# A change to a kernel

A Trainium2 kernel in Tile for eight cores. Each change is traced through the code before it is run; then its result is given, and at the end why.

## The inputs

From the reference program:

~~~python
D_MODEL = 2048
BATCH = 1
SEQ = 256
DEPTH = 1
CHUNK = 64
D_MIX = D_MODEL
GMLP_HEADS = 8
GMLP_HEAD_DIM = 128
GMLP_WIDTH = GMLP_HEADS * GMLP_HEAD_DIM
GMLP_BLOCK = 128
MLA_HEADS = 8
MLA_NOPE = 128
MLA_ROPE = 64
MLA_QK = MLA_NOPE + MLA_ROPE
MLA_V = 128
MLA_WIDTH = MLA_HEADS * MLA_V
MLA_Q_RANK = 512
MLA_KV_RANK = 256
ROPE_THETA = 10000.0
Q_BLOCK = 128
PEER_HEADS = 8
PEER_N_KEYS = 128
PEER_N_EXPERTS = PEER_N_KEYS * PEER_N_KEYS
PEER_D_KEY = 256
PEER_D_HALF = PEER_D_KEY // 2
PEER_TOPK = 16
PEER_TOKEN_BLOCK = 128
RMS_EPS = 1e-6
IN_COLS = 2 * GMLP_WIDTH + MLA_Q_RANK + MLA_KV_RANK + MLA_ROPE
SPLIT_POINTS = (2 * GMLP_WIDTH, 2 * GMLP_WIDTH + MLA_Q_RANK, 2 * GMLP_WIDTH + MLA_Q_RANK + MLA_KV_RANK)
kernel_name = "hybrid_gmlp_mla_peer_block"
_drawn_inputs = setup_float32
def setup_float32(seed: int = 0) -> dict:
    key = jax.random.key(0)
    ks = jax.random.split(key, 18)
    f32 = jnp.float32
    nrm = lambda k, shape, scale: jax.random.normal(k, shape, f32) * scale
    gain = lambda k, n: 1.0 + 0.05 * jax.random.normal(k, (DEPTH, n), f32)
    return {
        "x": nrm(ks[0], (BATCH, SEQ, D_MODEL), 1.0),
        "norm_mix_g": gain(ks[1], D_MODEL),
        "w_in": nrm(ks[2], (DEPTH, D_MODEL, IN_COLS), D_MODEL ** -0.5),
        "gmlp_vnorm_g": gain(ks[3], GMLP_WIDTH),
        "gmlp_ws": nrm(ks[4], (DEPTH, GMLP_HEADS, GMLP_BLOCK, GMLP_BLOCK), GMLP_BLOCK ** -0.5),
        "gmlp_bs": 1.0 + nrm(ks[5], (DEPTH, GMLP_HEADS, GMLP_BLOCK), 0.1),
        "mla_qnorm_g": gain(ks[6], MLA_Q_RANK),
        "mla_w_uq": nrm(ks[7], (DEPTH, MLA_Q_RANK, MLA_HEADS * MLA_QK), MLA_Q_RANK ** -0.5),
        "mla_kvnorm_g": gain(ks[8], MLA_KV_RANK),
        "mla_w_ukv": nrm(ks[9], (DEPTH, MLA_KV_RANK, MLA_HEADS * (MLA_NOPE + MLA_V)), MLA_KV_RANK ** -0.5),
        "mla_qk_q_g": gain(ks[10], MLA_QK),
        "mla_qk_k_g": gain(ks[11], MLA_QK),
        "w_out": nrm(ks[12], (DEPTH, D_MIX, D_MODEL), D_MIX ** -0.5),
        "norm_ffn_g": gain(ks[13], D_MODEL),
        "peer_w_q": nrm(ks[14], (DEPTH, D_MODEL, PEER_HEADS * PEER_D_KEY), D_MODEL ** -0.5),
        "peer_subkeys": nrm(ks[15], (DEPTH, PEER_HEADS, 2, PEER_N_KEYS, PEER_D_HALF), PEER_D_HALF ** -0.5),
        "peer_u": nrm(ks[16], (DEPTH, PEER_N_EXPERTS, D_MODEL), D_MODEL ** -0.5),
        "peer_v": nrm(ks[17], (DEPTH, PEER_N_EXPERTS, D_MODEL), PEER_HEADS ** -0.5),
    }
def setup_float32(seed=0):
    import zlib
    import numpy as np
    out = dict(_drawn_inputs(seed))
    spreads = {}
    factors = {'mla_qnorm_g': 4.453,
     'mla_kvnorm_g': 4.081,
     'mla_qk_q_g': 4.693,
     'mla_qk_k_g': 4.761,
     'gmlp_vnorm_g': 8.0,
     'gmlp_bs': 3.117,
     'norm_ffn_g': 3.927}
    for name, (base, spread) in spreads.items():
        noise = np.random.default_rng([zlib.crc32(name.encode()), seed]).standard_normal(out[name].shape)
        drawn = base * np.exp(spread * noise) if base else spread * noise
        out[name] = __import__('jax').numpy.asarray(drawn.astype(out[name].dtype))
    for name, factor in factors.items():
        out[name] = (out[name] * factor).astype(out[name].dtype)
    return out
def setup_inputs():
    return {k: jnp.asarray(v).astype(jnp.bfloat16) for k, v in setup_float32(0).items()}
~~~

## The kernel

This version passes the check below. Parts that the changes do not touch are left out, as marked.

~~~python
import numpy as np
import ml_dtypes
import concourse.bass as bass
from concourse import mybir
AL = mybir.AluOpType
AF = mybir.ActivationFunctionType
AX = mybir.AxisListType
BF = mybir.dt.bfloat16
F32 = mybir.dt.float32
U32 = mybir.dt.uint32
C8 = ("core_a", "core_b", "hbm")
EPS = 1e-6
_bf16 = ml_dtypes.bfloat16
def input_shard_spec():
    return {
        "w_out": (None, None, C8),
        "peer_w_q": (None, None, C8),
        "mla_w_uq": (None, None, C8),
        "mla_w_ukv": (None, None, C8),
        "gmlp_ws": (None, C8, None, None),
        "gmlp_bs": (None, C8, None),
        "gmlp_vnorm_g": (None, C8),
# ... lines 23 to 33 left out
    for tt in range(2):
# ... lines 35 to 44 left out
def kernel(tc, ins, outs):
    nc = tc.nc
    out = outs[0]
    mm = nc.tensor.matmul
    tr = nc.tensor.transpose
    V, S, G, Q = nc.vector, nc.scalar, nc.gpsimd, nc.sync
    ET = mybir.EngineType
    import contextlib
    with contextlib.ExitStack() as es:
        P = es.enter_context(tc.sbuf_pool(name="sb", bufs=1))
        PT = es.enter_context(tc.psum_pool(name="pt", bufs=2))
        PP = es.enter_context(tc.psum_pool(name="pp", bufs=4))
        es.enter_context(nc.allow_non_contiguous_dma("small gains"))
        VR = es.enter_context(tc.sbuf_pool(name="vr", bufs=1))
        UR = es.enter_context(tc.sbuf_pool(name="ur", bufs=1))
        top = [36 * 1024, 28 * 1024, 20 * 1024, 0]
        def sb(shape, dt, name, **k):
            return P.tile(shape, dt, name=name, **k)
        def va(shape, dt, name, off=None):
            n = int(np.prod(shape[1:])) * (4 if dt in (F32, U32) else 2)
            n = (n + 31) // 32 * 32
            if off is None:
                z = int(name in ("pr", "prb", "x2T", "sq", "PTs", "qkT")) or 2 * int(name in ("qkR", "krr", "t1", "t2", "qkb")) or 3 * int(name in ("ctb", "stb", "u1", "uT", "krs", "t3", "t4", "bsB", "vm", "gB"))
                off = top[z]
                top[z] += n
                assert top[0] <= 56 * 1024 and top[1] <= 36 * 1024 and top[2] <= 28 * 1024 and top[3] <= 8192, (name, top)
            return VR.tile(shape, dt, name=name, offset=off)
        def ur(shape, dt, name, slot):
            return UR.tile(shape, dt, name=name, offset=slot * 4096)
        def pt():
            return PT.tile([128, 1024], BF, name="ptt", tag="ptt")
        def pp():
            return PP.tile([128, 512], F32, name="ppt", tag="ppt")
        def pu():
            return PT.tile([128, 512], F32, name="put", tag="put")
        def after(inst, prev):
            tc.add_manual_dep(
                inst.ins, prev.ins.name,
                mybir.DependencyInfo(mybir.DependencyClass.Sync, mybir.DependencyReason.DATA), reason="load order",
            )
# ... lines 85 to 89 left out
        ident = sb([128, 128], BF, "ident")
# ... lines 91 to 97 left out
        onesF = sb([128, 128], F32, "onesF")
# ... lines 99 to 109 left out
        ioC = sb([128, 128, 16], BF, "ioC")
        def rpow(dst, src, n):
            G.tensor_tensor(out=dst, in0=src, in1=mhalf[0 : src.shape[0], 0:n], op=AL.pow)
        T = [sb([128, 8, 256], BF, f"T{i}") for i in range(4)]
        stC = sb([8, 256], F32, "stC")
        stV = sb([8, 256], F32, "stV")
        x2A = [sb([128, 8, 256], BF, f"x2A{m}") for m in range(2)]
        st2A = sb([8, 256], F32, "st2A")
        R4 = [sb([128, 48], BF, f"R4_{i}") for i in range(2)]
        cAll, mixA, mixB = T[0], T[1], T[2]
        Gr = [T[0], T[1]]
        RS = [T[2], T[3]]
        shared = [*T, stC, stV, *x2A, st2A, *R4]
        cc = es.enter_context(
            tc.collective(replica_groups=[list(range(8))], shared_outs=[t[:] for t in shared], sems=16)
        )
        sems = list(cc.sems)
        es.enter_context(tc.manual_schedule())
        def bcast(dst, src, **pat):
            s = sems.pop(0)
            inc = cc.remote_dma_broadcast_einops(dst, src, remote_sem=s, **pat)
            cc.wait_inc(s, inc, acquire=[dst])
        x_sb = va([128, 2, 2048], BF, "x_sb", 0)
        xin = ins["x"]
        for tt in range(2):
            Q.dma_start(out=x_sb[:, tt, :], in_=xin[0, tt * 128 : tt * 128 + 128, :])
        gmix = va([128, 16], BF, "gmix")
        S.dma_start(out=gmix[:], in_=ins["norm_mix_g"][0, :].rearrange("(p k) -> p k", k=16))
        S.dma_start(out=grow[0:4, :], in_=ins["mla_qnorm_g"][0, :].rearrange("(k p) -> k p", p=128))
        S.dma_start(out=grow[4:6, :], in_=ins["mla_kvnorm_g"][0, :].rearrange("(k p) -> k p", p=128))
        S.dma_start(out=grow[6:8, 0:64], in_=ins["mla_kvnorm_g"][0, 192:256].partition_broadcast(2))
        pid = Q.partition_id()
        win = va([128, 16, 384], BF, "win", 8192)
        w_in = ins["w_in"]
        def wcols(off):
            return w_in[0, :, bass.ds(off, 128)].rearrange("(p k) c -> p k c", k=16)
# ... lines 146 to 148 left out
        Q.dma_start(out=win[:, 0:8, 256:384], in_=wc[:, 0:8, :])
        Q.dma_start(out=win[:, 8:16, 256:384], in_=wc[:, 8:16, :])
        oh8 = va([8, 1], BF, "oh8")
        own = sb([128, 8], BF, "own")
        eye8 = nc.inline_tensor(np.eye(8, dtype=_bf16), name="eye8")
        Q.dma_start(out=oh8[:], in_=eye8[:, bass.ds(pid, 1)])
        Q.dma_start(out=win[:, :, 128:256], in_=wcols(1024 + pid * 128))
        wuq = va([128, 4, 192], BF, "wuq")
        Q.dma_start(out=wuq[:], in_=ins["mla_w_uq"][0, :, :].rearrange("(k p) c -> p k c", p=128))
        wukv = va([128, 2, 256], BF, "wukv")
        Q.dma_start(out=wukv[:], in_=ins["mla_w_ukv"][0, :, :].rearrange("(k p) c -> p k c", p=128))
        cst = va([128, 260], F32, "cst")
        ctab = nc.inline_tensor(_consts(), name="ctab")
        Q.dma_start(out=cst[:], in_=ctab[:])
        brow = va([1, 2, 128], BF, "brow")
        Q.dma_start(out=brow[:, 0, :], in_=ins["gmlp_vnorm_g"][0:1, :])
        Q.dma_start(out=brow[:, 1, :], in_=ins["gmlp_bs"][0, 0:1, :])
        grw = va([1, 2, 192], BF, "grw")
        Q.dma_start(out=grw[:, 0, :], in_=ins["mla_qk_q_g"][0:1, :])
        Q.dma_start(out=grw[:, 1, :], in_=ins["mla_qk_k_g"][0:1, :])
        ws_sb = va([128, 128], BF, "ws_sb")
        Q.dma_start(out=ws_sb[:], in_=ins["gmlp_ws"][0, 0, :, :])
        gate1 = []
        gate1.append(Q.dma_start(out=win[:, :, 0:128], in_=wcols(pid * 128)))
        gate1.append(Q.dma_start(out=own[:], in_=eye8[bass.ds(pid, 1), :].to_broadcast([128, 8])))
        gffn = sb([128, 2], BF, "gffn")
        gate1.append(Q.dma_start(out=gffn[:], in_=ins["norm_ffn_g"][0, :].rearrange("(p m) -> p m", m=2)))
        sk = va([128, 2, 128], BF, "sk")
        gate1.append(Q.dma_start(out=sk[:], in_=ins["peer_subkeys"][0, 0, :, :, :].rearrange("h n d -> n h d")))
        wout = va([128, 16, 256], BF, "wout", 57344)
        woutr = ins["w_out"][0, :, :].rearrange("(k p) c -> p k c", p=128)
        gate1.append(Q.dma_start(out=wout[:, 8:16, :], in_=woutr[:, 8:16, :]))
        xc = va([128, 2, 256], BF, "xc")
        gate1.append(Q.dma_start(out=xc[:], in_=xin[0, :, bass.ds(pid * 256, 256)].rearrange("(a p) c -> p a c", p=128)))
        gate2 = [Q.dma_start(out=wout[:, 0:8, :], in_=woutr[:, 0:8, :])]
        UT = [None] * 16
        ust = [None] * 16
        Vt = [None] * 16
        wq = sb([128, 8, 2, 256], BF, "wq")
        def load_u(i):
            ust[i] = P.tile([128, 2048], BF, name="ust", tag="ust", bufs=3)
            return Q.dma_start(out=ust[i][:], in_=ins["peer_u"][0, i * 128 : i * 128 + 128, :])
        def trans_u(i, engines):
            UT[i] = ur([128, 16, 128], BF, f"UT{i}", i)
            for h in range(2):
                p = pt()
                for kk in range(8):
                    k = h * 8 + kk
                    R, m = k // 2, k % 2
                    tr(p[:, kk * 128 : kk * 128 + 128], ust[i][:, R * 256 + m : R * 256 + 256 : 2], ident[:])
                dst, src = UT[i][:, h * 8 : h * 8 + 8, :], p[:].rearrange("p (a b) -> p a b", a=8)
                if engines[h] == "v":
                    V.tensor_copy(dst, src)
                else:
                    S.copy(dst, src)
        def load_wq():
            return Q.dma_start(out=wq[:], in_=ins["peer_w_q"][0, :, :].rearrange("(r p m) c -> p r m c", p=128, m=2))
        def load_v(i):
            Vt[i] = VR.tile([128, 2048], BF, name=f"V{i}", offset=i * 4096)
            return Q.dma_start(out=Vt[i][:], in_=ins["peer_v"][0, i * 128 : i * 128 + 128, :])
        for i in range(3):
            lu2 = load_u(i)
            gate2.append(lu2)
        def warm(n):
            wrm = pp()
            for _ in range(n):
                mm(wrm[:, 0:512], lhsT=wz[:, 0:128], rhs=wz[:], start=True, stop=True)
        warm(8)
        ssx = va([128, 2], F32, "ssx")
        junk = va([128, 2048], BF, "junk", 28672)
        for tt in range(2):
# ... lines 220 to 223 left out
        V.tensor_scalar(out=gm1[:], in0=gmix[:], scalar1=-1.0, scalar2=None, op0=AL.add)
        xT = va([128, 16, 256], BF, "xT", 20480)
        for tt in range(2):
# ... lines 227 to 232 left out
        V.tensor_scalar(out=ssx[:], in0=ssx[:], scalar1=EPS, scalar2=None, op0=AL.add)
        rpow(rx[:], ssx[:], 2)
        xg = ur([128, 16, 256], BF, "xg", 14)
# ... lines 236 to 246 left out
        rxB = va([128, 256], F32, "rxB")
# ... lines 248 to 259 left out
        V.scalar_tensor_tensor(out=cT[:], in0=pc[:, 0:256], scalar=gcol[:, 0:1], in1=rxB[:], op0=AL.mult, op1=AL.mult)
        bcast(cAll[:], cT[:], repeat="R p t -> S p R t")
        c1 = va([128, 256], F32, "c1")
        V.tensor_tensor(out=c1[:], in0=pc[:, 0:256], in1=rxB[:], op=AL.mult)
        sqc = va([128, 256], BF, "sqc")
        V.tensor_tensor(out=sqc[:], in0=c1[:], in1=c1[:], op=AL.mult)
# ... lines 266 to 290 left out
        V.scalar_tensor_tensor(out=gqc[:], in0=gcol[:, 2:3], scalar=192 ** -0.5, in1=gcol[:, 3:4], op0=AL.mult, op1=AL.mult)
# ... lines 292 to 303 left out
        for tt in range(2):
# ... lines 305 to 309 left out
        for tt in range(2):
            S.activation(v_sb[:, tt, :], pv[:, tt * 128 : tt * 128 + 128], AF.Gelu_apprx_tanh, scale=rx[:, tt : tt + 1])
        for tt in range(2):
# ... lines 313 to 316 left out
        def rope(dst, src, w, t1, t2):
            for h in range(2):
                V.tensor_tensor(out=t2[:, :, h * 32 : h * 32 + 32], in0=src[:, :, 32 - 32 * h : 64 - 32 * h], in1=stb[:, w, :, h, :], op=AL.mult)
            V.tensor_tensor(out=t1[:], in0=src, in1=ctb[:, w, :, :], op=AL.mult)
            V.tensor_tensor(out=dst, in0=t1[:], in1=t2[:], op=AL.add)
# ... lines 322 to 325 left out
        for tt in range(2):
            mm(pms[:, 128 + tt * 4 : 130 + tt * 4], lhsT=stC[:, tt * 128 : tt * 128 + 128], rhs=cst[0:8, 256:258], start=True, stop=True)
        for tt in range(2):
            mm(pms[:, tt * 64 : tt * 64 + 64], lhsT=cAll[64:128, 6, tt * 128 : tt * 128 + 128], rhs=ident[64:128, 64:128], start=True, stop=True)
        for tt in range(2):
            for k in range(2):
                mm(pkv[:, tt * 256 : tt * 256 + 256], lhsT=cAll[:, 4 + k, tt * 128 : tt * 128 + 128], rhs=wukv[:, k, :], start=k == 0, stop=k == 1)
        for tt in range(2):
            for k in range(4):
                mm(pq[:, tt * 192 : tt * 192 + 192], lhsT=cAll[:, k, tt * 128 : tt * 128 + 128], rhs=wuq[:, k, :], start=k == 0, stop=k == 3)
        psv = pp()
        for tt in range(2):
            mm(psv[0:1, tt * 128 : tt * 128 + 128], lhsT=st[:, tt : tt + 1], rhs=identF[:], start=True, stop=True)
        warm(3)
        M3 = va([128, 2, 2], F32, "M3")
        V.tensor_scalar(out=M3[:], in0=pms[:, 128:136].rearrange("p (a b) -> p a b", a=2)[:, :, 0:2], scalar1=EPS, scalar2=None, op0=AL.add)
        rkv = va([128, 2], F32, "rkv")
        rpow(rkv[:], M3[:, :, 1], 2)
# ... lines 344 to 348 left out
        ss = va([128, 3, 2], F32, "ss")
# ... lines 350 to 355 left out
        for tt in range(2):
            S.activation(jq2[:], pkv[:, tt * 256 : tt * 256 + 128], AF.Square, accum_out=ss[:, 1, tt : tt + 1])
        rope(krr[:], krs[:], 1, t1, t2)
        for tt in range(2):
# ... lines 360 to 373 left out
        V.tensor_tensor(out=ss[:, 1, :], in0=ss[:, 1, :], in1=Mi[:], op=AL.mult)
        V.tensor_tensor(out=ss[:, 1, :], in0=ss[:, 1, :], in1=ss[:, 2, :], op=AL.add)
        V.tensor_scalar(out=ss[:, 1, :], in0=ss[:, 1, :], scalar1=1.0 / 192, scalar2=EPS, op0=AL.mult, op1=AL.add)
        ak = va([128, 2], F32, "ak")
        rpow(ak[:], ss[:, 1, :], 2)
        for tt in range(2):
# ... lines 380 to 384 left out
        V.tensor_tensor(out=a2k[:], in0=ak[:], in1=rkv[:], op=AL.mult)
        for tt in range(2):
            S.activation(qkb[:, tt, 1, 0:128], pkv[:, tt * 256 : tt * 256 + 128], AF.Copy, scale=a2k[:, tt : tt + 1])
            V.tensor_scalar(out=qkb[:, tt, 1, 128:192], in0=krr[:, tt, :], scalar1=ak[:, tt : tt + 1], scalar2=None, op0=AL.mult)
        V.tensor_scalar(out=ss[:, 2, :], in0=M3[:, :, 0], scalar1=EPS, scalar2=None, op0=AL.mult)
        V.scalar_tensor_tensor(out=ss[:, 0, :], in0=ss[:, 0, :], scalar=1.0 / 192, in1=ss[:, 2, :], op0=AL.mult, op1=AL.add)
# ... lines 391 to 394 left out
        for tt in range(2):
            tr(pT[:, tt * 128 : tt * 128 + 128], qkb[:, tt, 1, 0:128], ident[:])
        for tt in range(2):
# ... lines 398 to 402 left out
        for tt in range(2):
            tr(pT2[:, tt * 128 : tt * 128 + 128], qkb[:, tt, 0, 0:128], ident[:])
        for tt in range(2):
            tr(pT2[0:64, 256 + tt * 128 : 384 + tt * 128], qkb[:, tt, 0, 128:192], ident[:])
        V.tensor_scalar(out=qkT[:, 0, :], in0=pT2[:, 0:256], scalar1=gqc[:], scalar2=None, op0=AL.mult)
        V.tensor_copy(qkR[:, 1, :], pT[0:64, 256:512])
        V.tensor_copy(qkR[:, 0, :], pT2[0:64, 256:512])
        for tt in range(2):
            S.activation(vm[:, tt, :], pkv[:, tt * 256 + 128 : tt * 256 + 256], AF.Copy, scale=rkv[:, tt : tt + 1])
        def gmlp_a():
            pr3 = pp()
            for tt in range(2):
                mm(pr3[:, 256 + tt : 257 + tt], lhsT=stV[:, tt * 128 : tt * 128 + 128], rhs=cst[0:8, 258:259], start=True, stop=True)
            msv = va([128, 2], F32, "msv")
            V.tensor_scalar(out=msv[:], in0=pr3[:, 256:258], scalar1=EPS, scalar2=None, op0=AL.add)
            rv = va([128, 2], F32, "rv")
            rpow(rv[:], msv[:], 2)
            return pr3, rv
        vs = va([128, 2, 128], BF, "vs")
        av = va([128, 2, 128], F32, "av")
        def gmlp_v(rv):
            for tt in range(2):
                V.tensor_scalar(out=vs[:, tt, :], in0=v_sb[:, tt, :], scalar1=rv[:, tt : tt + 1], scalar2=None, op0=AL.mult)
        def gmlp_s(pr3):
            for tt in range(2):
                mm(pr3[:, tt * 128 : tt * 128 + 128], lhsT=vs[:, tt, :], rhs=wsT[:], start=True, stop=True)
        def gmlp_b(pr3):
            V.scalar_tensor_tensor(
                out=av[:], in0=pr3[:, 0:256].rearrange("p (a b) -> p a b", a=2), scalar=gcol[:, 1:2],
                in1=bsB[:].unsqueeze(1).to_broadcast([128, 2, 128]), op0=AL.mult, op1=AL.add,
            )
        pu_ = pp()
        def u_part(b):
            for k in range(b * 8, b * 8 + 8):
                mm(pu_[:, 0:256], lhsT=win[:, k, 0:128], rhs=xg[:, k, :], start=k == 0, stop=k == 15)
        def gmlp_u():
            u1 = va([128, 256], F32, "u1")
            V.tensor_tensor(out=u1[:], in0=pu_[:, 0:256], in1=rxB[:], op=AL.mult)
            uT = va([128, 256], BF, "uT")
            S.activation(uT[:], u1[:], AF.Gelu_apprx_tanh)
            return uT
        def gmlp_c(av, uT):
            aT = va([128, 256], BF, "aT")
            ga1 = V.tensor_tensor(out=aT[:], in0=av[:].rearrange("p a b -> p (a b)"), in1=uT[:], op=AL.mult)
            after(lu2, ga1)
            bcast(mixA[:], aT[:], repeat="R p t -> S p R t")
        PTs = va([128, 3, 128], BF, "PTs")
        smx = va([128, 2], F32, "smx")
# ... lines 451 to 453 left out
        ga = gmlp_a()
        pS = [pu(), pu()]
        for tt in range(2):
# ... lines 457 to 461 left out
        for tt in range(2):
            n = 128 * (tt + 1)
            V.tensor_reduce(out=smx[:, tt : tt + 1], in_=pS[tt][:, 0:n], axis=AX.X, op=AL.max, negate=True)
            V.tensor_tensor(out=smx[:, tt : tt + 1], in0=smx[:, tt : tt + 1], in1=a2q[:, tt : tt + 1], op=AL.mult)
            S.activation(pr[:, tt, 0:n], pS[tt][:, 0:n], AF.Exp, bias=smx[:, tt : tt + 1], scale=a2q[:, tt : tt + 1], accum_out=ssm[:, tt : tt + 1])
        u_part(0)
        u_part(1)
        pPT = pt()
        pb2 = pp()
        for tt in range(2):
            n = 128 * (tt + 1)
            q0 = tt * 128
            V.reciprocal(ssm[:, tt : tt + 1], ssm[:, tt : tt + 1])
            V.tensor_scalar(out=prb[:, tt, 0:n], in0=pr[:, tt, 0:n], scalar1=ssm[:, tt : tt + 1], scalar2=None, op0=AL.mult)
        gmlp_v(ga[1])
        uT = gmlp_u()
        for tt in range(2):
            for b in range(tt + 1):
                s = tt + b
                tr(pPT[:, s * 128 : s * 128 + 128], prb[:, tt, b * 128 : b * 128 + 128], ident[:])
        gmlp_s(ga[0])
        for tt in range(2):
            n = 128 * (tt + 1)
            q0 = tt * 128
            V.tensor_copy(PTs[:, tt : tt + tt + 1, :], pPT[:, tt * 128 : tt * 128 + n].rearrange("p (a b) -> p a b", b=128))
            for b in range(tt + 1):
                mm(pb2[:, q0 : q0 + 128], lhsT=vm[:, b, :], rhs=PTs[:, tt + b, :], start=b == 0, stop=b == tt)
        bT = va([128, 256], BF, "bT")
        V.tensor_copy(bT[:], pb2[:, 0:256])
        bcast(mixB[:], bT[:], repeat="R p t -> S p R t")
        gmlp_b(ga[0])
        gmlp_c(av, uT)
        G.iota(io16[:], [[0, 16], [1, 16]], base=0, channel_multiplier=0, allow_small_or_imprecise_dtypes=True)
        G.iota(ioC[:], [[1, 128], [0, 16]], base=0, channel_multiplier=0, allow_small_or_imprecise_dtypes=True)
        gffnf = sb([128, 2], F32, "gffnf")
        V.tensor_copy(gffnf[:], gffn[:])
        px = [pu(), pu()]
        trans_u(0, "sv")
        trans_u(1, "sv")
        x2T = va([128, 2, 256], F32, "x2T")
        x2g = sb([128, 2, 256], BF, "x2g")
        for m in range(2):
            for R in range(8):
                mm(px[m][:, 0:256], lhsT=wout[:, 8 + R, m::2], rhs=mixB[:, R, :], start=R == 0, stop=False)
            for tt in range(2):
                mm(px[m][:, tt * 128 : tt * 128 + 128], lhsT=xc[:, tt, m::2], rhs=ident[:], start=False, stop=False)
        for m in range(2):
            for R in range(8):
                mm(px[m][:, 0:256], lhsT=wout[:, R, m::2], rhs=mixA[:, R, :], start=False, stop=R == 7)
            V.tensor_scalar(out=x2g[:, m, :], in0=px[m][:, 0:256], scalar1=gffnf[:, m : m + 1], scalar2=None, op0=AL.mult)
            bcast(x2A[m][:], x2g[:, m, :], repeat="R p t -> S p R t")
            S.copy(x2T[:, m, :], px[m][:, 0:256])
        sq = va([128, 2, 256], BF, "sq")
        S.activation(sq[:], x2T[:], AF.Square)
# ... lines 516 to 518 left out
        s2f = sb([1, 256], F32, "s2f")
        g2 = V.tensor_copy(s2f[:], pst[0:1, 0:256])
        bcast(st2A[:], s2f[:], repeat="R p t -> S (R p) t")
        after(load_u(3), g2)
        p = pt()
        for h in range(2):
            tr(p[:, h * 128 : h * 128 + 128], sk[:, h, :], ident[:])
        skT = sb([128, 2, 128], BF, "skT")
        V.tensor_copy(skT[:], p[:, 0:256].rearrange("p (a b) -> p a b", a=2))
        trans_u(2, "vs")
        x2r = sb([128, 2, 256], F32, "x2r")
        for tt in range(2):
            pr2 = pp()
            for m in range(2):
                tr(pr2[:, m * 128 : m * 128 + 128], x2T[:, m, tt * 128 : tt * 128 + 128], identF[:])
            V.tensor_copy(x2r[:, tt, :].rearrange("p (a b) -> p b a", b=2), pr2[:, 0:256].rearrange("p (b a) -> p b a", b=2))
        r2 = sb([128, 2], F32, "r2")
        r2s = sb([128, 2], F32, "r2s")
        dg = sb([128, 256], F32, "dg")
        rB = sb([128, 256], F32, "rB")
        def norm2():
            r2p = pp()
            for tt in range(2):
                mm(r2p[:, 256 + tt : 257 + tt], lhsT=st2A[:, tt * 128 : tt * 128 + 128], rhs=s2k[:], start=True, stop=True)
            V.tensor_scalar(out=r2s[:], in0=r2p[:, 256:258], scalar1=EPS, scalar2=None, op0=AL.add)
            rpow(r2[:], r2s[:], 2)
            for tt in range(2):
                V.tensor_scalar(out=dg[:, tt * 128 : tt * 128 + 128], in0=identF[:], scalar1=r2[:, tt : tt + 1], scalar2=None, op0=AL.mult)
            mm(r2p[:, 0:256], lhsT=onesF[:], rhs=dg[:], start=True, stop=True)
            V.tensor_copy(rB[:], r2p[:, 0:256])
        s2k = sb([8, 1], F32, "s2k")
        V.tensor_copy(s2k[:], cst[0:8, 259:260])
        A = sb([128, 16, 256], BF, "A")
        pas = {}
        def u_mm(i2):
            pa = pas[i2] = pu()
            for j in range(2):
                i = i2 * 2 + j
                for m in range(2):
                    for R in range(8):
                        mm(pa[:, j * 256 : j * 256 + 256], lhsT=UT[i][:, R * 2 + m, :], rhs=x2A[m][:, R, :], start=m + R == 0, stop=m + R == 8)
        def u_act(i2):
            at = P.tile([128, 2, 256], F32, name="at", tag="at", bufs=2)
            V.tensor_tensor(out=at[:], in0=pas[i2][:].rearrange("p (a b) -> p a b", a=2), in1=rB[:].unsqueeze(1).to_broadcast([128, 2, 256]), op=AL.mult)
            S.activation(A[:, i2 * 2 : i2 * 2 + 2, :], at[:], AF.Gelu_apprx_tanh)
        qs = sb([128, 2, 256], BF, "qs")
        mv = sb([128, 2, 2, 16], F32, "mv")
# ... lines 566 to 580 left out
        pss = [None, None]
        def queries():
            pq2 = [pp(), pp()]
            for m in range(2):
                for h in range(2):
                    for R in range(8):
                        mm(pq2[h][:, 0:256], lhsT=wq[:, R, m, h * 128 : h * 128 + 128], rhs=x2A[m][:, R, :], start=m + R == 0, stop=m + R == 8)
            S.copy(qs[:, 0, :], pq2[0][:, 0:256])
            V.tensor_copy(qs[:, 1, :], pq2[1][:, 0:256])
        def scores(tt):
            pss[tt] = pp()
            for h in range(2):
                mm(pss[tt][:, h * 128 : h * 128 + 128], lhsT=qs[:, h, tt * 128 : tt * 128 + 128], rhs=skT[:, h, :], start=True, stop=True)
        def topk_a(tt):
            for h in range(2):
                sc = pss[tt][:, h * 128 : h * 128 + 128]
                V.max(out=mv[:, tt, h, 0:8], in_=sc)
                V.max_index(out=mi[:, tt, h, 0:8], in_max=mv[:, tt, h, 0:8], in_values=sc)
                V.match_replace(out=s2[:, h, :], in_to_replace=mv[:, tt, h, 0:8], in_values=sc, imm_value=-3e38)
                V.max(out=mv[:, tt, h, 8:16], in_=s2[:, h, :])
                V.max_index(out=mi[:, tt, h, 8:16], in_max=mv[:, tt, h, 8:16], in_values=s2[:, h, :])
        def topk_b(tt):
            V.tensor_copy(mif[:, tt, :, :], mi[:, tt, :, :])
            V.tensor_tensor(
                out=cand[:], in0=mv[:, tt, 0, :].unsqueeze(2).to_broadcast([128, 16, 16]),
                in1=mv[:, tt, 1, :].unsqueeze(1).to_broadcast([128, 16, 16]), op=AL.add,
            )
            cf = cand[:].rearrange("p a b -> p (a b)")
            cf2 = cand2[:].rearrange("p a b -> p (a b)")
            V.max(out=tv[:, tt, 0:8], in_=cf)
            V.max_index(out=tp[:, tt, 0:8], in_max=tv[:, tt, 0:8], in_values=cf)
            V.match_replace(out=cf2, in_to_replace=tv[:, tt, 0:8], in_values=cf, imm_value=-3e38)
            V.max(out=tv[:, tt, 8:16], in_=cf2)
            V.max_index(out=tp[:, tt, 8:16], in_max=tv[:, tt, 8:16], in_values=cf2)
            V.tensor_scalar(out=nb[:, tt : tt + 1], in0=tv[:, tt, 0:1], scalar1=r2[:, tt : tt + 1], scalar2=-1.0, op0=AL.mult, op1=AL.mult)
            S.activation(ge[:, tt, :], tv[:, tt, :], AF.Exp, bias=nb[:, tt : tt + 1], scale=r2[:, tt : tt + 1], accum_out=gz[:, tt : tt + 1])
            V.tensor_scalar(out=tij[:, tt, 0, :], in0=tp[:, tt, :], scalar1=4, scalar2=None, op0=AL.logical_shift_right)
            V.tensor_scalar(out=tij[:, tt, 1, :], in0=tp[:, tt, :], scalar1=15, scalar2=None, op0=AL.bitwise_and)
            V.tensor_copy(tijb[:, tt, :, :], tij[:, tt, :, :])
            for h in range(2):
                V.tensor_tensor(out=ohs[:], in0=io16[:], in1=tijb[:, tt, h, :].unsqueeze(2).to_broadcast([128, 16, 16]), op=AL.is_equal)
                V.tensor_tensor(out=ohs[:], in0=ohs[:], in1=mif[:, tt, h, :].unsqueeze(1).to_broadcast([128, 16, 16]), op=AL.mult)
                V.tensor_reduce(out=e32[:, tt, h, :], in_=ohs[:], axis=AX.X, op=AL.add)
            V.tensor_copy(pk[:, tt, 0:2, :], e32[:, tt, :, :])
            V.reciprocal(gz[:, tt : tt + 1], gz[:, tt : tt + 1])
            V.tensor_scalar(out=pk[:, tt, 2, :], in0=ge[:, tt, :], scalar1=gz[:, tt : tt + 1], scalar2=None, op0=AL.mult)
        def send_pk(tt):
            pk_ps = pt()
            for a in range(3):
                tr(pk_ps[0:16, a * 128 : a * 128 + 128], pk[:, tt, a, :], ident[:])
            pkT = sb([16, 8, 3, 16], BF, f"pkT{tt}")
            V.tensor_copy(
                pkT[:].rearrange("p s a t -> p a s t"),
                pk_ps[0:16, 0:384].rearrange("p (a s t) -> p a s t", a=3, s=8),
            )
            bcast(R4[tt][:], pkT[:].rearrange("p s a t -> p s (a t)"), rearrange="R k S f -> S (R k) f")
        oh2, oh1, Gs = [None, None], [None, None], [None, None]
        def onehots(tt):
            oh2[tt] = ur([128, 128, 16], BF, f"oh2_{tt}", 4 + 2 * tt)
            oh1[tt] = ur([128, 128, 16], BF, f"oh1_{tt}", 5 + 2 * tt)
            bc = lambda o: R4[tt][:, o : o + 16].unsqueeze(1).to_broadcast([128, 128, 16])
            V.tensor_tensor(out=oh2[tt][:], in0=ioC[:], in1=bc(16), op=AL.is_equal)
            V.tensor_tensor(out=oh1[tt][:], in0=ioC[:], in1=bc(0), op=AL.is_equal)
            V.tensor_tensor(out=oh1[tt][:], in0=oh1[tt][:], in1=bc(32), op=AL.mult)
        def gates(tt):
            Gs[tt] = ur([128, 8, 16, 16], BF, f"Gs_{tt}", tt)
            for b in range(4):
                pg = pp()
                for t in range(4):
                    tk = b * 4 + t
                    mm(pg[:, t * 128 : t * 128 + 128], lhsT=oh2[tt][:, :, tk], rhs=oh1[tt][:, :, tk], start=True, stop=True)
                dst = Gs[tt][:, :, :, b * 4 : b * 4 + 4].rearrange("p c i t -> p (c i) t")
                src = pg[:].rearrange("p (t e) -> p e t", t=4)
                if b % 2:
                    V.tensor_copy(dst, src)
                else:
                    S.copy(dst, src)
            bcast(Gr[tt][:], Gs[tt][:].rearrange("p c i t -> p c (i t)"), rearrange="R p S f -> S p R f")
        H = [ur([128, 16, 128], BF, f"H{tt}", 2 + tt) for tt in range(2)]
        def hmul(tt, a, b):
            V.tensor_tensor(
                out=H[tt][:, a:b, :].rearrange("p i (r t) -> p i r t", r=8),
                in0=A[:, a:b, tt * 128 : tt * 128 + 128].rearrange("p i (r t) -> p i r t", r=8),
                in1=Gr[tt][:].rearrange("p r (i t) -> p i r t", i=16)[:, a:b, :, :], op=AL.mult,
            )
        nv = 0
        vd = []
        def next_v():
            i = len(vd)
            vd.append(load_v(i))
            if i >= 2:
                after(vd[i], vd[i - 2])
        for i in range(4, 16):
            load_u(i)
            if i == 4:
                after(load_wq(), g2)
            if i >= 6:
                next_v()
        while len(vd) < 16:
            next_v()
        u_mm(0)
        norm2()
        trans_u(3, "sv")
        u_act(0)
        u_mm(1)
        trans_u(4, "sv")
        trans_u(5, "sv")
        u_act(1)
        queries()
        trans_u(6, "sv")
        scores(0)
        scores(1)
        topk_a(0)
        u_mm(2)
        trans_u(7, "ss")
        u_act(2)
        topk_b(0)
        trans_u(8, "ss")
        u_mm(3)
        send_pk(0)
        trans_u(9, "ss")
        u_act(3)
        topk_a(1)
        u_mm(4)
        trans_u(10, "ss")
        u_act(4)
        topk_b(1)
        trans_u(11, "ss")
        u_mm(5)
        send_pk(1)
        trans_u(12, "sv")
        u_act(5)
        onehots(0)
        trans_u(13, "sv")
        u_mm(6)
        gates(0)
        trans_u(14, "sv")
        u_act(6)
        trans_u(15, "sv")
        onehots(1)
        u_mm(7)
        gates(1)
        hmul(0, 0, 4)
        hmul(0, 4, 8)
        hmul(0, 8, 12)
        hmul(0, 12, 14)
        u_act(7)
        hmul(0, 14, 16)
        for a in range(0, 16, 4):
            hmul(1, a, a + 4)
        flip = 0
        for tt in range(2):
            part = ur([128, 2048], BF, f"part_{tt}", 8 + tt)
            for j in range(4):
                po = pp()
                for i in range(16):
                    mm(po[:], lhsT=H[tt][:, i, :], rhs=Vt[i][:, j * 512 : j * 512 + 512], start=i == 0, stop=i == 15)
                (V.tensor_copy if j % 2 else S.copy)(part[:, j * 512 : j * 512 + 512], po[:])
            bcast(RS[tt][:], part[:].rearrange("p (s f) -> p s f", s=8), rearrange="R p S f -> S p R f")
        for tt in range(2):
            pf = pu()
            for R in range(8):
                mm(pf[:, 0:256], lhsT=ident[:], rhs=RS[tt][:, R, :], start=R == 0, stop=R == 7)
            fin = qs[:, tt, :]
            V.tensor_tensor(out=fin, in0=pf[:, 0:256], in1=x2r[:, tt, :], op=AL.add)
            bcast(x2A[tt][:], fin, repeat="R p t -> S p R t")
            Q.dma_start(out=out[0, tt * 128 : tt * 128 + 128, :].rearrange("p (r c) -> p r c", r=8), in_=x2A[tt][:])
~~~

## The check

Each version is built for the chip and then run in the instruction-level simulator with its race detector on. The run must end, and the outputs must be finite and agree with the reference within bounds. A version can fail by a data race, a semaphore race, a deadlock, NaN or inf, wrong values, a read of memory that it has not written, or a refusal by the build. The simulator fills memory that was never written with NaN and refuses most reads of bytes that still belong to an earlier tile. Tile gives a tile its slot at its first write; tiles of one tag take their slots in the order in which the code first writes them, while other ready work may be reordered; a deadlock over slots is found when the kernel is built.

## Change 1, to the kernel above

~~~diff
--- before.py
+++ after.py
@@ -75,6 +75,8 @@
             return PT.tile([128, 1024], BF, name="ptt", tag="ptt")
         def pp():
             return PP.tile([128, 512], F32, name="ppt", tag="ppt")
+        def ppb():
+            return PP.tile([128, 1024], BF, name="ppb", tag="ppt")
         def pu():
             return PT.tile([128, 512], F32, name="put", tag="put")
         def after(inst, prev):
@@ -110,7 +112,8 @@
         ioC = sb([128, 128, 16], BF, "ioC")
         def rpow(dst, src, n):
             G.tensor_tensor(out=dst, in0=src, in1=mhalf[0 : src.shape[0], 0:n], op=AL.pow)
-        T = [sb([128, 8, 256], BF, f"T{i}") for i in range(4)]
+        T = [sb([128, 8, 256], BF, f"T{i}") for i in range(3)]
+        T3 = [sb([128, 8, 128], BF, f"T3{i}") for i in range(2)]
         stC = sb([8, 256], F32, "stC")
         stV = sb([8, 256], F32, "stV")
         x2A = [sb([128, 8, 256], BF, f"x2A{m}") for m in range(2)]
@@ -118,10 +121,9 @@
         R4 = [sb([128, 48], BF, f"R4_{i}") for i in range(2)]
         cAll, mixA, mixB = T[0], T[1], T[2]
         Gr = [T[0], T[1]]
-        RS = [T[2], T[3]]
-        shared = [*T, stC, stV, *x2A, st2A, *R4]
+        shared = [*T, *T3, stC, stV, *x2A, st2A, *R4]
         cc = es.enter_context(
-            tc.collective(replica_groups=[list(range(8))], shared_outs=[t[:] for t in shared], sems=16)
+            tc.collective(replica_groups=[list(range(8))], shared_outs=[t[:] for t in shared], sems=24)
         )
         sems = list(cc.sems)
         es.enter_context(tc.manual_schedule())
@@ -177,10 +179,10 @@
         gate1.append(Q.dma_start(out=sk[:], in_=ins["peer_subkeys"][0, 0, :, :, :].rearrange("h n d -> n h d")))
         wout = va([128, 16, 256], BF, "wout", 57344)
         woutr = ins["w_out"][0, :, :].rearrange("(k p) c -> p k c", p=128)
-        gate1.append(Q.dma_start(out=wout[:, 8:16, :], in_=woutr[:, 8:16, :]))
+        gate1.append(Q.dma_start(out=wout[:, 0:8, :], in_=woutr[:, 0:8, :]))
         xc = va([128, 2, 256], BF, "xc")
         gate1.append(Q.dma_start(out=xc[:], in_=xin[0, :, bass.ds(pid * 256, 256)].rearrange("(a p) c -> p a c", p=128)))
-        gate2 = [Q.dma_start(out=wout[:, 0:8, :], in_=woutr[:, 0:8, :])]
+        gate2 = [Q.dma_start(out=wout[:, 8:16, :], in_=woutr[:, 8:16, :])]
         UT = [None] * 16
         ust = [None] * 16
         Vt = [None] * 16
@@ -188,9 +190,10 @@
         def load_u(i):
             ust[i] = P.tile([128, 2048], BF, name="ust", tag="ust", bufs=3)
             return Q.dma_start(out=ust[i][:], in_=ins["peer_u"][0, i * 128 : i * 128 + 128, :])
-        def trans_u(i, engines):
-            UT[i] = ur([128, 16, 128], BF, f"UT{i}", i)
-            for h in range(2):
+        def trans_u(i, engines, halves=(0, 1)):
+            if 0 in halves:
+                UT[i] = ur([128, 16, 128], BF, f"UT{i}", i)
+            for h in halves:
                 p = pt()
                 for kk in range(8):
                     k = h * 8 + kk
@@ -206,9 +209,10 @@
         def load_v(i):
             Vt[i] = VR.tile([128, 2048], BF, name=f"V{i}", offset=i * 4096)
             return Q.dma_start(out=Vt[i][:], in_=ins["peer_v"][0, i * 128 : i * 128 + 128, :])
-        for i in range(3):
+        for i in range(5):
             lu2 = load_u(i)
-            gate2.append(lu2)
+            if i < 3:
+                gate2.append(lu2)
         def warm(n):
             wrm = pp()
             for _ in range(n):
@@ -336,7 +340,9 @@
         psv = pp()
         for tt in range(2):
             mm(psv[0:1, tt * 128 : tt * 128 + 128], lhsT=st[:, tt : tt + 1], rhs=identF[:], start=True, stop=True)
-        warm(3)
+        pu_ = pp()
+        for k in range(16):
+            mm(pu_[:, 0:256], lhsT=win[:, k, 0:128], rhs=xg[:, k, :], start=k == 0, stop=k == 15)
         M3 = va([128, 2, 2], F32, "M3")
         V.tensor_scalar(out=M3[:], in0=pms[:, 128:136].rearrange("p (a b) -> p a b", a=2)[:, :, 0:2], scalar1=EPS, scalar2=None, op0=AL.add)
         rkv = va([128, 2], F32, "rkv")
@@ -404,6 +410,10 @@
             tr(pT2[:, tt * 128 : tt * 128 + 128], qkb[:, tt, 0, 0:128], ident[:])
         for tt in range(2):
             tr(pT2[0:64, 256 + tt * 128 : 384 + tt * 128], qkb[:, tt, 0, 128:192], ident[:])
+        u1 = va([128, 256], F32, "u1")
+        V.tensor_tensor(out=u1[:], in0=pu_[:, 0:256], in1=rxB[:], op=AL.mult)
+        uT = va([128, 256], BF, "uT")
+        S.activation(uT[:], u1[:], AF.Gelu_apprx_tanh)
         V.tensor_scalar(out=qkT[:, 0, :], in0=pT2[:, 0:256], scalar1=gqc[:], scalar2=None, op0=AL.mult)
         V.tensor_copy(qkR[:, 1, :], pT[0:64, 256:512])
         V.tensor_copy(qkR[:, 0, :], pT2[0:64, 256:512])
@@ -431,20 +441,9 @@
                 out=av[:], in0=pr3[:, 0:256].rearrange("p (a b) -> p a b", a=2), scalar=gcol[:, 1:2],
                 in1=bsB[:].unsqueeze(1).to_broadcast([128, 2, 128]), op0=AL.mult, op1=AL.add,
             )
-        pu_ = pp()
-        def u_part(b):
-            for k in range(b * 8, b * 8 + 8):
-                mm(pu_[:, 0:256], lhsT=win[:, k, 0:128], rhs=xg[:, k, :], start=k == 0, stop=k == 15)
-        def gmlp_u():
-            u1 = va([128, 256], F32, "u1")
-            V.tensor_tensor(out=u1[:], in0=pu_[:, 0:256], in1=rxB[:], op=AL.mult)
-            uT = va([128, 256], BF, "uT")
-            S.activation(uT[:], u1[:], AF.Gelu_apprx_tanh)
-            return uT
         def gmlp_c(av, uT):
             aT = va([128, 256], BF, "aT")
             ga1 = V.tensor_tensor(out=aT[:], in0=av[:].rearrange("p a b -> p (a b)"), in1=uT[:], op=AL.mult)
-            after(lu2, ga1)
             bcast(mixA[:], aT[:], repeat="R p t -> S p R t")
         PTs = va([128, 3, 128], BF, "PTs")
         smx = va([128, 2], F32, "smx")
@@ -464,50 +463,47 @@
             V.tensor_reduce(out=smx[:, tt : tt + 1], in_=pS[tt][:, 0:n], axis=AX.X, op=AL.max, negate=True)
             V.tensor_tensor(out=smx[:, tt : tt + 1], in0=smx[:, tt : tt + 1], in1=a2q[:, tt : tt + 1], op=AL.mult)
             S.activation(pr[:, tt, 0:n], pS[tt][:, 0:n], AF.Exp, bias=smx[:, tt : tt + 1], scale=a2q[:, tt : tt + 1], accum_out=ssm[:, tt : tt + 1])
-        u_part(0)
-        u_part(1)
-        pPT = pt()
+        gmlp_s(ga[0])
+        trans_u(0, "ss")
+        gmlp_b(ga[0])
+        gmlp_c(av, uT)
+        pPT = ppb()
         pb2 = pp()
+        gmlp_v(ga[1])
         for tt in range(2):
             n = 128 * (tt + 1)
             q0 = tt * 128
             V.reciprocal(ssm[:, tt : tt + 1], ssm[:, tt : tt + 1])
             V.tensor_scalar(out=prb[:, tt, 0:n], in0=pr[:, tt, 0:n], scalar1=ssm[:, tt : tt + 1], scalar2=None, op0=AL.mult)
-        gmlp_v(ga[1])
-        uT = gmlp_u()
         for tt in range(2):
             for b in range(tt + 1):
                 s = tt + b
                 tr(pPT[:, s * 128 : s * 128 + 128], prb[:, tt, b * 128 : b * 128 + 128], ident[:])
-        gmlp_s(ga[0])
         for tt in range(2):
             n = 128 * (tt + 1)
             q0 = tt * 128
             V.tensor_copy(PTs[:, tt : tt + tt + 1, :], pPT[:, tt * 128 : tt * 128 + n].rearrange("p (a b) -> p a b", b=128))
             for b in range(tt + 1):
                 mm(pb2[:, q0 : q0 + 128], lhsT=vm[:, b, :], rhs=PTs[:, tt + b, :], start=b == 0, stop=b == tt)
+        trans_u(1, "sv")
         bT = va([128, 256], BF, "bT")
         V.tensor_copy(bT[:], pb2[:, 0:256])
         bcast(mixB[:], bT[:], repeat="R p t -> S p R t")
-        gmlp_b(ga[0])
-        gmlp_c(av, uT)
         G.iota(io16[:], [[0, 16], [1, 16]], base=0, channel_multiplier=0, allow_small_or_imprecise_dtypes=True)
         G.iota(ioC[:], [[1, 128], [0, 16]], base=0, channel_multiplier=0, allow_small_or_imprecise_dtypes=True)
         gffnf = sb([128, 2], F32, "gffnf")
         V.tensor_copy(gffnf[:], gffn[:])
         px = [pu(), pu()]
-        trans_u(0, "sv")
-        trans_u(1, "sv")
         x2T = va([128, 2, 256], F32, "x2T")
         x2g = sb([128, 2, 256], BF, "x2g")
         for m in range(2):
             for R in range(8):
-                mm(px[m][:, 0:256], lhsT=wout[:, 8 + R, m::2], rhs=mixB[:, R, :], start=R == 0, stop=False)
+                mm(px[m][:, 0:256], lhsT=wout[:, R, m::2], rhs=mixA[:, R, :], start=R == 0, stop=False)
             for tt in range(2):
                 mm(px[m][:, tt * 128 : tt * 128 + 128], lhsT=xc[:, tt, m::2], rhs=ident[:], start=False, stop=False)
         for m in range(2):
             for R in range(8):
-                mm(px[m][:, 0:256], lhsT=wout[:, R, m::2], rhs=mixA[:, R, :], start=False, stop=R == 7)
+                mm(px[m][:, 0:256], lhsT=wout[:, 8 + R, m::2], rhs=mixB[:, R, :], start=False, stop=R == 7)
             V.tensor_scalar(out=x2g[:, m, :], in0=px[m][:, 0:256], scalar1=gffnf[:, m : m + 1], scalar2=None, op0=AL.mult)
             bcast(x2A[m][:], x2g[:, m, :], repeat="R p t -> S p R t")
             S.copy(x2T[:, m, :], px[m][:, 0:256])
@@ -519,7 +515,6 @@
         s2f = sb([1, 256], F32, "s2f")
         g2 = V.tensor_copy(s2f[:], pst[0:1, 0:256])
         bcast(st2A[:], s2f[:], repeat="R p t -> S (R p) t")
-        after(load_u(3), g2)
         p = pt()
         for h in range(2):
             tr(p[:, h * 128 : h * 128 + 128], sk[:, h, :], ident[:])
@@ -536,27 +531,29 @@
         r2s = sb([128, 2], F32, "r2s")
         dg = sb([128, 256], F32, "dg")
         rB = sb([128, 256], F32, "rB")
-        def norm2():
-            r2p = pp()
+        n2 = []
+        def norm2_a():
+            n2.append(pp())
             for tt in range(2):
-                mm(r2p[:, 256 + tt : 257 + tt], lhsT=st2A[:, tt * 128 : tt * 128 + 128], rhs=s2k[:], start=True, stop=True)
-            V.tensor_scalar(out=r2s[:], in0=r2p[:, 256:258], scalar1=EPS, scalar2=None, op0=AL.add)
+                mm(n2[0][:, 256 + tt : 257 + tt], lhsT=st2A[:, tt * 128 : tt * 128 + 128], rhs=s2k[:], start=True, stop=True)
+            V.tensor_scalar(out=r2s[:], in0=n2[0][:, 256:258], scalar1=EPS, scalar2=None, op0=AL.add)
             rpow(r2[:], r2s[:], 2)
             for tt in range(2):
                 V.tensor_scalar(out=dg[:, tt * 128 : tt * 128 + 128], in0=identF[:], scalar1=r2[:, tt : tt + 1], scalar2=None, op0=AL.mult)
-            mm(r2p[:, 0:256], lhsT=onesF[:], rhs=dg[:], start=True, stop=True)
-            V.tensor_copy(rB[:], r2p[:, 0:256])
+        def norm2_b():
+            mm(n2[0][:, 0:256], lhsT=onesF[:], rhs=dg[:], start=True, stop=True)
+            V.tensor_copy(rB[:], n2[0][:, 0:256])
         s2k = sb([8, 1], F32, "s2k")
         V.tensor_copy(s2k[:], cst[0:8, 259:260])
         A = sb([128, 16, 256], BF, "A")
         pas = {}
-        def u_mm(i2):
-            pa = pas[i2] = pu()
-            for j in range(2):
-                i = i2 * 2 + j
-                for m in range(2):
-                    for R in range(8):
-                        mm(pa[:, j * 256 : j * 256 + 256], lhsT=UT[i][:, R * 2 + m, :], rhs=x2A[m][:, R, :], start=m + R == 0, stop=m + R == 8)
+        def u_blk(b):
+            i, m = b // 2, b % 2
+            if b % 4 == 0:
+                pas[b // 4] = pu()
+            for R in range(8):
+                j = (i % 2) * 256
+                mm(pas[i // 2][:, j : j + 256], lhsT=UT[i][:, R * 2 + m, :], rhs=x2A[m][:, R, :], start=m + R == 0, stop=m + R == 8)
         def u_act(i2):
             at = P.tile([128, 2, 256], F32, name="at", tag="at", bufs=2)
             V.tensor_tensor(out=at[:], in0=pas[i2][:].rearrange("p (a b) -> p a b", a=2), in1=rB[:].unsqueeze(1).to_broadcast([128, 2, 256]), op=AL.mult)
@@ -670,78 +667,97 @@
             vd.append(load_v(i))
             if i >= 2:
                 after(vd[i], vd[i - 2])
-        for i in range(4, 16):
+        for i in range(5, 16):
             load_u(i)
-            if i == 4:
+            if i == 5:
                 after(load_wq(), g2)
             if i >= 6:
                 next_v()
         while len(vd) < 16:
             next_v()
-        u_mm(0)
-        norm2()
-        trans_u(3, "sv")
-        u_act(0)
-        u_mm(1)
-        trans_u(4, "sv")
-        trans_u(5, "sv")
-        u_act(1)
-        queries()
-        trans_u(6, "sv")
-        scores(0)
-        scores(1)
-        topk_a(0)
-        u_mm(2)
-        trans_u(7, "ss")
-        u_act(2)
-        topk_b(0)
-        trans_u(8, "ss")
-        u_mm(3)
-        send_pk(0)
-        trans_u(9, "ss")
-        u_act(3)
-        topk_a(1)
-        u_mm(4)
-        trans_u(10, "ss")
-        u_act(4)
-        topk_b(1)
-        trans_u(11, "ss")
-        u_mm(5)
-        send_pk(1)
-        trans_u(12, "sv")
-        u_act(5)
-        onehots(0)
-        trans_u(13, "sv")
-        u_mm(6)
-        gates(0)
-        trans_u(14, "sv")
-        u_act(6)
-        trans_u(15, "sv")
-        onehots(1)
-        u_mm(7)
-        gates(1)
-        hmul(0, 0, 4)
-        hmul(0, 4, 8)
-        hmul(0, 8, 12)
-        hmul(0, 12, 14)
-        u_act(7)
-        hmul(0, 14, 16)
-        for a in range(0, 16, 4):
-            hmul(1, a, a + 4)
-        flip = 0
-        for tt in range(2):
-            part = ur([128, 2048], BF, f"part_{tt}", 8 + tt)
-            for j in range(4):
-                po = pp()
-                for i in range(16):
-                    mm(po[:], lhsT=H[tt][:, i, :], rhs=Vt[i][:, j * 512 : j * 512 + 512], start=i == 0, stop=i == 15)
-                (V.tensor_copy if j % 2 else S.copy)(part[:, j * 512 : j * 512 + 512], po[:])
-            bcast(RS[tt][:], part[:].rearrange("p (s f) -> p s f", s=8), rearrange="R p S f -> S p R f")
-        for tt in range(2):
-            pf = pu()
-            for R in range(8):
-                mm(pf[:, 0:256], lhsT=ident[:], rhs=RS[tt][:, R, :], start=R == 0, stop=R == 7)
-            fin = qs[:, tt, :]
-            V.tensor_tensor(out=fin, in0=pf[:, 0:256], in1=x2r[:, tt, :], op=AL.add)
-            bcast(x2A[tt][:], fin, repeat="R p t -> S p R t")
-            Q.dma_start(out=out[0, tt * 128 : tt * 128 + 128, :].rearrange("p (r c) -> p r c", r=8), in_=x2A[tt][:])
+        at_blk = {b: [] for b in range(32)}
+        for j in range(4, 16):
+            for h in range(2):
+                at_blk[2 * (j - 3) + h].append(lambda j=j, h=h: trans_u(j, "ss", (h,)))
+        at_blk[0] += [norm2_a, lambda: trans_u(3, "vv", (0,))]
+        at_blk[1] += [lambda: trans_u(3, "vv", (1,))]
+        at_blk[2] += [norm2_b]
+        at_blk[3] += [lambda: u_act(0), queries]
+        at_blk[5] += [lambda: scores(0), lambda: scores(1), lambda: topk_a(0)]
+        at_blk[7] += [lambda: topk_b(0), lambda: u_act(1)]
+        at_blk[10] += [lambda: send_pk(0), lambda: topk_a(1)]
+        at_blk[11] += [lambda: u_act(2), lambda: topk_b(1)]
+        at_blk[14] += [lambda: send_pk(1), lambda: onehots(0)]
+        at_blk[15] += [lambda: u_act(3)]
+        at_blk[17] += [lambda: gates(0), lambda: onehots(1)]
+        at_blk[19] += [lambda: u_act(4)]
+        at_blk[21] += [lambda: gates(1)]
+        at_blk[23] += [lambda: u_act(5)]
+        at_blk[25] += [lambda: hmul(0, 0, 6), lambda: hmul(0, 6, 12)]
+        at_blk[27] += [lambda: u_act(6), lambda: hmul(0, 12, 14), lambda: hmul(1, 0, 6)]
+        at_blk[31] += [lambda: u_act(7), lambda: hmul(0, 14, 16), lambda: hmul(1, 6, 12), lambda: hmul(1, 12, 16)]
+        for b in range(32):
+            u_blk(b)
+            for f in at_blk[b]:
+                f()
+        ownf = sb([128, 8], F32, "ownf")
+        V.tensor_copy(ownf[:], own[:])
+        part0 = ur([128, 8, 256], BF, "part0", 8)
+        p0f = part0[:].rearrange("p s f -> p (s f)")
+        for j in range(4):
+            po = pp()
+            for i in range(16):
+                mm(po[:], lhsT=H[0][:, i, :], rhs=Vt[i][:, j * 512 : j * 512 + 512], start=i == 0, stop=i == 15)
+            (V.tensor_copy if j % 2 else S.copy)(p0f[:, j * 512 : j * 512 + 512], po[:])
+        bcast(T[2][:], part0[:], rearrange="R p S f -> S p R f")
+        Vc = [Vt[i][:].rearrange("p (c f) -> p c f", c=8) for i in range(16)]
+        outr = out[0, :, :].rearrange("(a p) (r c) -> a p r c", a=2, r=8)
+        part1 = ur([128, 8, 128], BF, "part1", 9)
+        for j in range(2):
+            po = pp()
+            for i in range(16):
+                mm(po[:], lhsT=H[1][:, i, :], rhs=Vc[i][:, j * 4 : j * 4 + 4, 0:128], start=i == 0, stop=i == 15)
+            (V.tensor_copy if j % 2 else S.copy)(part1[:, j * 4 : j * 4 + 4, :], po[:].rearrange("p (c f) -> p c f", c=4))
+            if j == 0:
+                red0 = ur([128, 256], F32, "red0", 4)
+                V.tensor_reduce(out=red0[:], in_=T[2][:].rearrange("p r f -> p f r"), axis=AX.X, op=AL.add)
+                fin0 = qs[:, 0, :]
+                V.tensor_tensor(out=fin0, in0=red0[:], in1=x2r[:, 0, :], op=AL.add)
+                bcast(x2A[0][:], fin0, repeat="R p t -> S p R t")
+                Q.dma_start(out=outr[0], in_=x2A[0][:])
+        bcast(T3[0][:], part1[:], rearrange="R p S f -> S p R f")
+        RB = [T[0], T[1], x2A[1], T[2]]
+        finB = ur([128, 4, 256], BF, "finB", 5)
+        redB = ur([128, 256], F32, "redB", 6)
+        def fold(u):
+            if u < 2:
+                V.tensor_reduce(out=redB[:], in_=RB[u][:].rearrange("p r f -> p f r"), axis=AX.X, op=AL.add)
+                V.tensor_copy(finB[:, u, :], redB[:])
+            else:
+                pf = pu()
+                for R in range(8):
+                    mm(pf[:, 0:256], lhsT=ident[:], rhs=RB[u][:, R, :], start=R == 0, stop=R == 7)
+                V.tensor_copy(finB[:, u, :], pf[:, 0:256])
+            Q.dma_start(out=outr[1][:, 2 * u : 2 * u + 2, 128:256], in_=finB[:, u, :].rearrange("p (c f) -> p c f", c=2))
+        for u in range(4):
+            po = pp()
+            for i in range(16):
+                mm(po[:, 0:256], lhsT=H[1][:, i, :], rhs=Vc[i][:, 2 * u : 2 * u + 2, 128:256], start=i == 0, stop=i == 15)
+            partB = ur([128, 256], BF, f"partB{u}", 10 + u)
+            for c in range(2):
+                V.scalar_tensor_tensor(
+                    out=partB[:, c * 128 : c * 128 + 128], in0=x2r[:, 1, 128:256], scalar=ownf[:, 2 * u + c : 2 * u + c + 1],
+                    in1=po[:, c * 128 : c * 128 + 128], op0=AL.mult, op1=AL.add,
+                )
+            bcast(RB[u][:], partB[:], repeat="R p t -> S p R t")
+            if u == 1:
+                red1 = ur([128, 128], F32, "red1", 7)
+                V.tensor_reduce(out=red1[:], in_=T3[0][:].rearrange("p r f -> p f r"), axis=AX.X, op=AL.add)
+                fin1 = qs[:, 1, 0:128]
+                V.tensor_tensor(out=fin1, in0=red1[:], in1=x2r[:, 1, 0:128], op=AL.add)
+                bcast(T3[1][:], fin1, repeat="R p t -> S p R t")
+                Q.dma_start(out=outr[1][:, :, 0:128], in_=T3[1][:])
+            if u >= 2:
+                fold(u - 2)
+        fold(2)
+        fold(3)
~~~

### Trace

1. The diff in order.
 - Adds `ppb()`, a bf16 [128,1024] tile in tag `ppt`.
 - Cuts `T` to three tiles, adds two `T3` tiles, drops `RS`, and raises sems from 16 to 24.
 - Swaps the `wout` halves between `gate1` and `gate2`.
 - Adds `halves` to `trans_u`; loads five `ust` up front, three of them in `gate2`.
 - Replaces `warm(3)` by the whole `pu_` product; moves `u1`/`uT` up; removes `u_part`, `gmlp_u` and `after(lu2, ga1)`.
 - Reorders the attention section: `gmlp_s`, `trans_u(0)`, `gmlp_b`, `gmlp_c`, then `pPT`, `pb2`, `gmlp_v`, the probabilities, `trans_u(1)` and the `mixB` broadcast.
 - `px` takes `mixA` first, then `mixB`.
 - Removes `after(load_u(3), g2)`; splits `norm2`; replaces `u_mm` by `u_blk`; schedules through `at_blk`.
 - Rewrites the tail with `part0`, `part1`, `partB`, `RB`, `fold`, `red0`, `red1`, `redB`.

2. Is `ppb` legal in tag `ppt`? 1024 × 2 = 2048 bytes equals 512 × 4, one bank. Pool totals are ptt 2 + put 2 + ppt 4 = 8 banks, as before. Transposes write bf16 into a bf16 tile, with each output run 128 elements long and starting on a 4-byte boundary. That closes it.

3. SBUF: `T[3]` was 8 × 256 × 2 = 4096 bytes per partition; two `T3` at 8 × 128 × 2 = 2048 give the same. `ownf` adds 32 bytes. Growth is small.

4. Do 24 semaphores suffice? The printed old broadcasts are cAll, mixA, mixB, two x2A, st2A, two R4, two Gr, two RS and two final x2A: 13 or 14 plus those in omitted lines. Counting gives 14, so at most two unseen ones fit in 16. The new tail replaces four (two RS, two final) by T[2], x2A[0], T3[0], four RB and T3[1], eight in all. At most 16 − 4 + 8 = 20, below 24. Closed.

5. Can five early `load_u` calls hang the sync queue? `ust` has three buffers, so load 3 waits for the release of `ust[0]`, whose reader is `trans_u(0)`, and load 4 for `trans_u(1)`. Does either need something behind them on Q? `trans_u(0)` follows the cAll products on PE, so it matters whether the cAll broadcast sits on Q behind load 3. The old code held load 2 on Q with `after(lu2, ga1)`, and `ga1` stands on the vector engine, in written order, behind work on statistics and queries downstream of the cAll-era broadcasts, so those cannot have been queued behind it on Q. The inputs for `trans_u(0)` and `trans_u(1)` were loaded before. No cycle appears in the printed lines.

6. `pu_` early: `win[:, k, 0:128]` is in `gate1`, `xg` is written earlier, and `rxB` is printed before cT. The k loop starts at 0 and stops at 15, one bank. `u1` and `uT` are written before `gmlp_c(av, uT)`. Their region-3 sizes are unchanged. Closed.

7. The reordered attention section: who writes each operand of the moved `gmlp_s(ga[0])`? Its line is `mm(pr3[:, tt * 128 : tt * 128 + 128], lhsT=vs[:, tt, :], rhs=wsT[:], ...)`. The `vs` tile is made by `vs = va([128, 2, 128], BF, "vs")`. Its only printed writer is in `gmlp_v`: `V.tensor_scalar(out=vs[:, tt, :], in0=v_sb[:, tt, :], scalar1=rv[...], ...)`.
 The old order was `gmlp_v(ga[1])`, `gmlp_u()`, three transposes, `gmlp_s(ga[0])`. The new order is `gmlp_s(ga[0])`, `trans_u(0, "ss")`, `gmlp_b`, `gmlp_c`, `pPT`, `pb2`, and only then `gmlp_v(ga[1])`.
 At tt=0 the matmul reads `vs[:, 0, :]`, 256 bytes per partition, and at tt=1 `vs[:, 1, :]`; neither has been written in code order.

8. Could another line close that? `gmlp_v` needs `ga[1]`, which exists only after `ga = gmlp_a()`; between that and the moved call, the only omitted lines are five in the loop building `pS`, which the change does not touch. The old sequence had its call printed below, and the diff moves exactly that call; a second call hidden there would make the printed one redundant. Could Tile wait for the later write instead? Dependencies are tracked from access history as instructions are traced, so the read precedes the write, and the later write gets at most a write-after-read edge. Tile gives `vs` its slot at the first write, so at the read the tile owns nothing: the bytes at its `VR` offset are unwritten or belong to whatever tile was there. The suspicion stands.

9. Remaining places. `px`: start at R=0 with mixA, and the stop at mixB R=7; `wout` halves match (0:8 with mixA, 8:16 with mixB). `u_blk`: b=0 opens i=0, m=0 with start; b=1 stops at m=1, R=7; b=2 starts columns 256:512 of the same bank. By the Trainium skill's PSUM page its first matmul clears the bank's bits, but group 0 is complete, so its data stay. b=31 ends i=15.
 `trans_u(j)` for j=4 runs after blocks 2 and 3 and is used at 8; j=15 runs after 24 and 25 and is used at 30.

10. UR slots: `oh2_0` takes slot 4 after block 14, and UT4 is last read in block 9; `Gs_0` in slot 0 after block 17; H in slots 2 and 3 after blocks 25 and 27; `red0` in slot 4 after `gates(0)`. Remote reuse of T[0]: a sender's partB follows `red0` on its vector queue, which needs part0 from every core, each behind its `hmul(0)` work. Closed.

11. The certain fault is step 7: PE reads `vs` before its only writer, on every schedule, ahead of everything in the tail. NaN from unwritten bytes would be a consequence of that read, and wrong finite values are less likely because the read itself is refused or poisoned. The forecast is a read of memory not yet written or still another tile's.

Verdict before the run: it reads memory that it has not written, or goes out of bounds (chance of passing: 3 in 100).

### Result

The version read memory that it had not written, or went out of bounds.

~~~text
concourse.bass_interp.WorkerFailure: Worker process crashed during simulation: 2 (exit code 1), 4 (exit code 1), 5 (exit code 1), 6 (exit code 1), 8 (exit code 1)
Worker 2 raised RuntimeError: Attempt to read data for sbuf tensor vs_587 (id: 96) accessed memory that's uninitialized
(The other workers' errors are in this exception's `raised`, and on stderr.)
~~~

## Trying a fix

Step 7 found this fault: worker 2's tensor `vs_587` (id 96) is the `vs` that the moved `gmlp_s(ga[0])` reads before `gmlp_v(ga[1])` writes it. A repair must put the writer in front; moving it keeps the early `mixA` broadcast, which moving `gmlp_s` back would lose.

~~~diff
--- before.py
+++ after.py
@@ -464,4 +464,5 @@
             V.tensor_tensor(out=smx[:, tt : tt + 1], in0=smx[:, tt : tt + 1], in1=a2q[:, tt : tt + 1], op=AL.mult)
             S.activation(pr[:, tt, 0:n], pS[tt][:, 0:n], AF.Exp, bias=smx[:, tt : tt + 1], scale=a2q[:, tt : tt + 1], accum_out=ssm[:, tt : tt + 1])
+        gmlp_v(ga[1])
         gmlp_s(ga[0])
         trans_u(0, "ss")
@@ -470,5 +471,4 @@
         pPT = ppb()
         pb2 = pp()
-        gmlp_v(ga[1])
         for tt in range(2):
             n = 128 * (tt + 1)
~~~

`gmlp_v(ga[1])` needs only `v_sb` and `rv`, both made earlier, so `vs` is whole before the matmul and `av` and `aT` follow in order. No tile, bank or semaphore is added. The main risk is a fault in the tail that the crash hid, chiefly a remote write into `T[2]` before its `red0` read; `part1` on the vector queue and `red1` order that one. Chance of passing: 85 in 100.

The patched version passed the check.

The run confirms the cause: with `gmlp_v(ga[1])` above `gmlp_s(ga[0])` the read of `vs` is ordered behind its write and the check passes, as no hidden fault in the tail showed. The patch was not run on a chip. It cures the fault and keeps the early `mixA` broadcast. The two scalings in `gmlp_v` now stand ahead of `gmlp_b` and `gmlp_c` on the vector engine. The printed code shows no other place to mend.

## Why change 1 failed

The rule comes from the code and from Tile's tracking of access history: a consumer waits only for a write traced before it, and a later write can at most be ordered behind the read. Before the change `gmlp_v(ga[1])` stood above `gmlp_s(ga[0])`, which protected the same lines.

A chip would be harmed too. By the code, stale SBUF bytes would enter `pr3`, then `av`, `aT` and `mixA` (not run).

The trace in hindsight. The forecast was right. Step 7 decided it, by setting the moved `gmlp_s(ga[0])` against the only printed writer of `vs`, and step 8 excluded a rescue by a later write; both hold. So do the counts in steps 2 and 4: eight banks, 14 printed broadcasts before the change, eight in the new tail.

Step 8 rested partly on the left-out lines of the `pS` loop, and the message now settles that none of them writes `vs`. It also decides step 8's alternative for the bytes: uninitialized, not another tile's. Steps 4 and 5 lean on unprinted broadcasts and their queue. The patched version keeps 24 semaphores and the five early loads and passes, which bears both steps out.

To carry over. When a change moves calls to helper functions that share a tile, list for each moved reader the helper that writes the tile, and check that the writer's call still comes first in code order, since a read traced before its write gets no wait for it.
